# A change to a kernel

A Trainium2 kernel in raw Bass. Each change is traced through the code before it is run; then its result is given, and at the end why.

## The inputs

From the reference program:

~~~python
D_MODEL = 1024
BATCH = 1
SEQ = 512
DEPTH = 1
DEC_BATCH = 1
DEC_SEQ = 32
PAST_LEN = 256
CHUNK = 64
Q_BLOCK = 128
HG_HEADS = 4
HG_KDIM = 128
HG_VDIM = 128
HG_WIDTH = HG_HEADS * HG_KDIM
FOX_HEADS = 8
FOX_HEAD_DIM = 64
FOX_WIDTH = FOX_HEADS * FOX_HEAD_DIM
MIX_WIDTH = HG_WIDTH + FOX_WIDTH
IN_SPLITS = [HG_WIDTH, 2 * HG_WIDTH, 3 * HG_WIDTH, 4 * HG_WIDTH,
             4 * HG_WIDTH + FOX_WIDTH, 4 * HG_WIDTH + 2 * FOX_WIDTH, 4 * HG_WIDTH + 3 * FOX_WIDTH]
IN_COLS = 4 * HG_WIDTH + 3 * FOX_WIDTH + FOX_HEADS
N_EXPERTS = 16
N_GROUPS = 4
EXPERTS_PER_GROUP = N_EXPERTS // N_GROUPS
TOP_K = 2
D_EXPERT = 512
N_MOD = 6
FOX_F_BIAS_INIT = 3.0
EPS = 1e-6
kernel_name = 'hybrid_hgrn2_fox_moe_stream_step'
_drawn_inputs = setup_inputs
def setup_inputs(seed: int = 0) -> dict:
    key = jax.random.key(seed)
    ks = jax.random.split(key, 24)
    f32 = jnp.float32
    def nrm(k, shape, scale=1.0):
        return jax.random.normal(k, shape, f32) * scale
    d_in = D_MODEL ** -0.5
    return {
        'x_prompt': nrm(ks[0], (BATCH, SEQ, D_MODEL)),
        'x_sample': nrm(ks[1], (DEC_BATCH, DEC_SEQ, D_MODEL)),
        'cache_fox_k': nrm(ks[2], (DEPTH, DEC_BATCH, PAST_LEN, FOX_HEADS, FOX_HEAD_DIM)),
        'cache_fox_v': nrm(ks[3], (DEPTH, DEC_BATCH, PAST_LEN, FOX_HEADS, FOX_HEAD_DIM)),
        'cache_fox_logf': jax.nn.log_sigmoid(FOX_F_BIAS_INIT + nrm(ks[4], (DEPTH, DEC_BATCH, PAST_LEN, FOX_HEADS))),
        'state_hgrn': nrm(ks[5], (DEPTH, DEC_BATCH, HG_HEADS, HG_KDIM, HG_VDIM), 0.5),
        'c_prompt': nrm(ks[6], (BATCH, D_MODEL)),
        'c_sample': nrm(ks[7], (DEC_BATCH, D_MODEL)),
        'norm_mix_gain': 1.0 + nrm(ks[8], (DEPTH, D_MODEL), 0.02),
        'norm_ffn_gain': 1.0 + nrm(ks[9], (DEPTH, D_MODEL), 0.02),
        'w_ada': nrm(ks[10], (DEPTH, D_MODEL, N_MOD * D_MODEL), 0.5 * d_in),
        'b_ada': nrm(ks[11], (DEPTH, N_MOD * D_MODEL), 0.02),
        'w_in': nrm(ks[12], (DEPTH, D_MODEL, IN_COLS), d_in),
        'hg_lower_bounds': nrm(ks[13], (DEPTH, HG_WIDTH), 0.1),
        'hg_norm_gain': 1.0 + nrm(ks[14], (DEPTH, HG_WIDTH), 0.02),
        'fox_f_bias': FOX_F_BIAS_INIT + nrm(ks[15], (DEPTH, FOX_HEADS), 0.1),
        'fox_out_gain': 1.0 + nrm(ks[16], (DEPTH, FOX_WIDTH), 0.02),
        'w_out': nrm(ks[17], (DEPTH, MIX_WIDTH, D_MODEL), MIX_WIDTH ** -0.5),
        'w_router': nrm(ks[18], (D_MODEL, N_EXPERTS), d_in),
        'b_router': nrm(ks[19], (N_EXPERTS,), 0.01),
        'w_exp_gate': nrm(ks[20], (DEPTH, N_EXPERTS, D_MODEL, D_EXPERT), d_in),
        'w_exp_up': nrm(ks[21], (DEPTH, N_EXPERTS, D_MODEL, D_EXPERT), d_in),
        'w_exp_down': nrm(ks[22], (DEPTH, N_EXPERTS, D_EXPERT, D_MODEL), D_EXPERT ** -0.5),
        'final_norm_gain': 1.0 + nrm(ks[23], (D_MODEL,), 0.02),
    }
def setup_inputs(seed=0):
    import zlib
    import numpy as np
    out = dict(_drawn_inputs(seed))
    spreads = {}
    factors = {'state_hgrn': 8.0,
     'hg_norm_gain': 28.959,
     'fox_out_gain': 16.862,
     'final_norm_gain': 8.467,
     'norm_ffn_gain': 4.035}
    for name, (base, spread) in spreads.items():
        noise = np.random.default_rng([zlib.crc32(name.encode()), seed]).standard_normal(out[name].shape)
        drawn = base * np.exp(spread * noise) if base else spread * noise
        out[name] = jnp.asarray(drawn.astype(out[name].dtype))
    for name, factor in factors.items():
        out[name] = (out[name] * factor).astype(out[name].dtype)
    return out
~~~

## The kernel

This version passes the check below. Parts that the changes do not touch are left out, as marked.

~~~python
from contextlib import ExitStack
import concourse.bass as bass
from concourse import mybir
F32 = mybir.dt.float32
I32 = mybir.dt.int32
ALU = mybir.AluOpType
ACT = mybir.ActivationFunctionType
AX = mybir.AxisListType
P = 128
D = 1024
KT = D // P
SEQ, NDEC, PAST = 512, 32, 256
TOK = SEQ + NDEC
HALF = TOK // 2
NTILE = 5
ROWS = [P] * 4 + [NDEC]
HGH, HW = 4, 512
FH, FD = 8, 64
# ... lines 19 to 27 stand in the diff
NEG = -1e30
def wide(ap):
    return ap.unsqueeze(2).broadcast_to([P, NTILE, NE])
def levels(n):
    return [i for i, half in enumerate(LEVELS) if 2 * half <= n]
def bcast(ap, parts):
    return ap.partition_broadcast(parts)
def build(nc, a, out):
    ctx = ExitStack()
    with ctx:
        def sb(name, shape, dt=F32):
            return ctx.enter_context(nc.sbuf_tensor(name, shape, dt))
        def sem(name):
            return ctx.enter_context(nc.semaphore(name))
        W = sb("weights", [P, 12 * SLOT])
        x = sb("x", [P, NTILE, D])
        hT = sb("hT", [P, KT, TOK])
        R = sb("R", [P, 18560])
        ident = sb("ident", [P, P])
        cpad = sb("cpad", [P, KT, 32])
        st = sb("stats", [P, 160])
        bank = [ctx.enter_context(nc.psum_tensor(f"bank{i}", [P, 512], F32)) for i in range(8)]
        def view(t, off, *shape):
            n = 1
            for s in shape:
                n *= s
            v = t[:, off:off + n]
            if len(shape) == 2:
                v = v.rearrange("p (a b) -> p a b", b=shape[1])
            if len(shape) == 3:
                v = v.rearrange("p (a b c) -> p a b c", b=shape[1], c=shape[2])
            return v
# ... lines 60 to 125 left out
        h2_d = dram("h2_d", (TOK, D))
        y_d = dram("y_d", (2 * TOK, D))
# ... lines 128 to 158 left out
        for step, after in reversed(list(zip(range(-1, NTILE), (1, 4, 6, 8, 10, 11)))):
# ... lines 160 to 210 left out
        rank, before, last = {}, {}, {}
# ... lines 212 to 219 left out
        def taken(eng, name):
            who, n = rank[name]
            eng.wait_ge(read_out[who], n)
        order = {"act": [], "dve": []}
        def read(eng, name, ins):
            assert rank[name] == (eng, len(order[eng]) + 1), name
            order[eng].append(name)
            ins.then_inc(read_out[eng], 1)
# ... lines 228 to 282 left out
        s_rd = sem("routing_ready")
# ... lines 284 to 287 left out
        def vlink(dve, ins):
            steps["dve"] += 1
            ins.then_inc(s_dv, 1)
            dve.wait_ge(s_dv, steps["dve"])
# ... lines 292 to 317 left out
        for r, first in enumerate(("hT00", "hf00", "fk0")):
            for k in range(KT):
                lastuse[f"ada{r}_{k}"] = first if k < (2 if r == 0 else 4) else f"ada{r}"
# ... lines 321 to 330 left out
            eng.wait_ge(s_w[s], value)
        def wslot(name, width):
            s, _, n, _ = loads[name]
# ... lines 334 to 360 stand in the diff
        msk6 = view(R, 5904, NTILE + 1, NE)
        msk = msk6[:, 0:NTILE, :]
        cmps = [view(R, 320 * n, NTILE * NG, EPG, EPG) for n in range(2)]
        before4 = view(R, T0 + 160, EPG, EPG)
        gts = view(R, T0 + 240, NTILE, NE)
        t80 = [view(R, T0 + 320 + 80 * n, NTILE, NE) for n in range(6)]
        g20 = [view(R, T0 + 800 + 20 * n, NTILE, NG) for n in range(8)]
        brt = view(R, T0 + 960, NE)
        s5 = [view(R, T0 + 992 + 8 * n, NTILE) for n in range(6)]
        gA, gB = view(R, T0 + 912, NTILE), view(R, T0 + 920, NTILE)
        tri = view(R, T0 + 1072, P)
        ones = view(R, T0 + 1200, P)
# ... lines 373 to 393 stand in the diff
        fing = view(hflat, 2 * D, D)
        jk = view(hflat, 3 * D, D)
        s_ya = [sem(f"y_rows_in{i}") for i in range(NTILE)]
        s_ph3 = sem("final_in")
        s_ga = sem("higher_output_gated")
        s_gated = sem("combined_and_gated")
        s_comb = sem("residual_added")
# ... lines 401 to 413 stand in the diff
            dst = wexp(par)[piece // 2]
            src = (wg, wu, wd)[piece // 2][:, bass.ds(e, 1), :, :].rearrange("p o k f -> p (o k) f")
            ks = dst.shape[1] // 2
            ks = slice((piece % 2) * ks, (piece % 2 + 1) * ks)
            sp.dma_start(dst[:, ks, :], src[:, ks, :]).then_inc(s_we[par][place % 2], 16)
# ... lines 419 to 423 left out
        def _(sp):
# ... lines 425 to 429 left out
            for name, _, _ in ring:
# ... lines 431 to 441 left out
                elif name.startswith("wo"):
                    k = int(name[2])
                    sp.dma_start(wslot(name, D), w_out[:, 2 * k:2 * k + 2, :]).then_inc(s_w[s], 16)
# ... lines 445 to 447 left out
            def first_pieces(e, places, pieces):
                for place, piece in zip(places, pieces):
                    load_piece(sp, e, place, e, piece, recent.pop(0))
                    recent.append((s_we[e][place % 2], 16 * (place // 2 + 1)))
# ... lines 452 to 458 left out
            sp.wait_ge(s_x2, 2 * NTILE)
            first_pieces(1, (2, 3), (2, 3))
# ... lines 461 to 467 stand in the diff
                sp.dma_start(gateF[0:n, gi, :], bcast(mod_d[gi, 5 * D:6 * D], n)).then_inc(s_ph3, 16)
            sp.dma_start(fing, bcast(a["final_norm_gain"], P)).then_inc(s_ph3, 16)
            sp.wait_ge(s_rd, 1)
            def next_expert(par, e, uses):
# ... lines 472 to 481 stand in the diff
                    else:
                        before = (s_we[par][piece % 2], uses * 48 + 16 * (piece // 2))
                    load_piece(sp, par, piece, e, piece, before)
            with sp.Fori(1, NE // 3) as three:
# ... lines 486 to 494 stand in the diff
                sp.dma_start(yb[i][0:n, :], y_d[TOK + i * P:TOK + i * P + n, :]).then_inc(s_ya[i], 16)
            for i in range(NTILE):
# ... lines 497 to 508 left out
        def _(pool):
# ... lines 510 to 512 left out
            plink(pool, g.memset(ident[:], 0.0))
            g.affine_select(ident[:], ident[:], [[-1, P]], ALU.not_equal, 1.0, base=0,
                            channel_multiplier=1).then_inc(s_ident, 1)
            g.memset(cpad[:], 0.0).then_inc(s_cpad, 1)
            g.iota(ip, [[0, 32]], base=0, channel_multiplier=1)
            g.iota(it, [[1, 32]], base=0, channel_multiplier=0).then_inc(s_iota, 1)
# ... lines 519 to 537 left out
            for h in range(HGH):
                taken(pool, f"hq{h}1")
                g.tensor_scalar(qs[:, h, :], qs[:, h, :], float(P) ** -0.5, None, ALU.mult).then_inc(s_qs, 1)
# ... lines 541 to 593 left out
            def mask_future(q):
                blk = ckB[:, :, q * P:(q + 1) * P] if q < 4 else ckS[0:NDEC, :, PAST:]
                g.affine_select(blk, blk, [[0, FH], [-1, ROWS[q]]], ALU.is_ge, NEG, base=0,
                                channel_multiplier=1).then_inc(s_mask, 1)
# ... lines 598 to 617 left out
            for gi in range(2):
                n = P if gi == 0 else NDEC
                pool.dma_start(mod1[0:n, gi, :], bcast(mod_d[gi, SLOT:2 * SLOT], n)).then_inc(s_mod1, 16)
                pool.dma_start(mod2[0:n, gi, :], bcast(mod_d[gi, 4 * D:5 * D], n)).then_inc(s_mod1, 16)
            pool.dma_start(ngain, bcast(a["norm_ffn_gain"][0], P)).then_inc(s_mod1, 16)
            for n, q in enumerate(QT[1:]):
# ... lines 624 to 629 left out
            plink(pool, g.memset(tri, 1.0))
            g.affine_select(tri, tri, [[1, P]], ALU.is_gt, 0.0, base=0, channel_multiplier=-1)
# ... lines 632 to 638 stand in the diff
                       allow_small_or_imprecise_dtypes=True)
                ins = g.iota(entry[:, c * NTILE:(c + 1) * NTILE, 1], [[P, NTILE]], base=(c - 8) * TOK, channel_multiplier=1,
                             allow_small_or_imprecise_dtypes=True)
            ins.then_inc(s_rc, 1)
            def residual(i):
                n = ROWS[i]
                pool.wait_ge(s_x[i], 32)
                for c in range(2):
                    taken(pool, f"y{i}{c if i < 4 else 0}")
                    xs = x[0:n, i, c * 512:(c + 1) * 512]
                    g.tensor_tensor(xs, xs, gt[c][0:n, :], ALU.add).then_inc(s_x2, 1)
            def shift_h2(i):
                n, gi = ROWS[i], i // 4
                pool.wait_ge(s_h2a, i + 1)
                g.tensor_tensor(h2[i][0:n, :], h2[i][0:n, :], mod1[0:n, gi, D:2 * D], ALU.add).then_inc(s_h2, 1)
                pool.wait_ge(s_h2, i + 1)
                pool.dma_start(h2_d[i * P:i * P + n, :], h2[i][0:n, :]).then_inc(s_h2w[i % 2], 16)
# ... lines 656 to 658 left out
                shift_h2(i - 1)
            shift_h2(3)
# ... lines 661 to 699 stand in the diff
                g.tensor_tensor(x[0:n, i, :], x[0:n, i, :], ya[i][0:n, :], ALU.add).then_inc(s_comb, 1)
        @block.scalar
        def _(act):
            A = nc.scalar
            filled(act, "cT")
            act.wait_ge(s_cpad, 1)
            A.copy(gainT, bank[0][:, 16:24])
            read("act", "cT", A.activation(cpad[:, :, 0:2].rearrange("p k g -> p g k"),
                                           bank[0][:, 0:16].rearrange("p (g k) -> p g k", g=2), ACT.Silu))
            act.wait_ge(s_ident, 1)
            for i in range(NTILE):
# ... lines 711 to 714 left out
                A.activation(h1[0][0:n, :], x[0:n, i, :], ACT.Square, accum_out=st[0:n, i:i + 1]).then_inc(s_ss, 1)
            for i in range(NTILE):
                n = ROWS[i]
                for c in range(2):
                    filled(act, f"hT{i}{c}")
                    read("act", f"hT{i}{c}", A.copy(hT[:, 4 * c:4 * c + 4, i * P:i * P + n],
# ... lines 721 to 742 left out
            for h in range(HGH):
# ... lines 744 to 746 left out
                A.activation(ex, ex, ACT.Ln, bias=1.0).then_inc(s_ln, 1)
                act.wait_ge(s_kx, h + 1)
                A.activation(kk[:, h, :], fr, ACT.Exp).then_inc(s_kk, 1)
# ... lines 750 to 763 left out
            def exp_levels(i):
                n = ROWS[i]
                for lv in levels(n):
                    seen["lv"] += 1
                    act.wait_ge(s_lv, seen["lv"])
                    A.activation(X[i % 2][:, lv, :, 0:n], X[i % 2][:, lv, :, 0:n], ACT.Exp).then_inc(s_le, 1)
            def exp_ends(i):
                n = ROWS[i]
                act.wait_ge(s_ke, i + 1)
                A.activation(E[i % 2][:, :, 0:n], bb[:, :, i * P:i * P + n], ACT.Exp).then_inc(s_le, 1)
                A.activation(kE[i % 2][:, :, 0:n], kE[i % 2][:, :, 0:n], ACT.Exp).then_inc(s_le, 1)
# ... lines 775 to 777 left out
            A.activation(ssel[0:8, 0:TOK], ssel[0:8, 0:TOK], ACT.Ln, bias=1.0).then_inc(s_ln, 1)
# ... lines 779 to 803 left out
            def fox_squares(n_q):
# ... lines 805 to 809 left out
                A.activation(osq[0:n, :], foxo[0:n, q, :], ACT.Square, accum_out=st[0:n, 80 + n_q:81 + n_q]).then_inc(s_fq, 1)
# ... lines 811 to 838 left out
            for i in range(NTILE):
# ... lines 840 to 843 left out
                read("act", f"m{i}0", A.copy(hT[:, 0:4, i * P:i * P + n],
                                             bank[(0, 2)[i % 2]][:, :].rearrange("p (k t) -> p k t", k=4)[:, :, 0:n]))
            def square_x2(i):
                n = ROWS[i]
                act.wait_ge(s_x2, 2 * i + 2)
                A.activation(h2[i][0:n, :], x[0:n, i, :], ACT.Square, accum_out=st[0:n, 90 + i:91 + i]).then_inc(s_x2q, 1)
            def h2_turned(i):
# ... lines 851 to 853 left out
                for c in range(2):
                    filled(act, f"r{i}{c}")
                    read("act", f"r{i}{c}", A.copy(h2T[i % 2][:, 4 * c:4 * c + 4, 0:n],
# ... lines 857 to 859 left out
            for i in range(NTILE):
                h2_turned(i)
                if i + 2 < NTILE:
# ... lines 863 to 893 stand in the diff
                A.activation(ya[i][0:n, :], ya[i][0:n, :], ACT.Copy, scale=gA[0:n, i:i + 1]).then_inc(s_ga, 1)
            gate_a(0)
            gate_a(1)
            gate_a(2)
            for i in range(NTILE):
# ... lines 899 to 904 left out
                A.activation(jk[0:n, :], x[0:n, i, :], ACT.Square, accum_out=st[0:n, 100 + i:101 + i]).then_inc(s_fsq, 1)
        def route(dve, V):
            vlink(dve, V.memset(prb, 0.0))
            filled(dve, "lg")
            lb = bank[2][:, 0:NTILE * NE].rearrange("p (n e) -> p n e", e=NE)
            vlink(dve, V.tensor_copy(prb[:, 0:4, :], lb[:, 0:4, :]))
            read("dve", "lg", V.tensor_copy(prb[0:NDEC, 4, :], lb[0:NDEC, 4, :]))
# ... lines 912 to 920 left out
            def ranks(values, rk):
                n = values.shape[1]
                greater, equal = (c[:, 0:n] for c in cmps)
                other, own = (values.unsqueeze(d).broadcast_to([P, n, EPG, EPG]) for d in (2, 3))
                V.tensor_tensor(greater, other, own, ALU.is_gt)
                vlink(dve, V.tensor_tensor(equal, other, own, ALU.is_equal))
                vlink(dve, V.tensor_tensor(equal, equal, before4.unsqueeze(1).broadcast_to([P, n, EPG, EPG]), ALU.mult))
                vlink(dve, V.tensor_tensor(greater, greater, equal, ALU.add))
                vlink(dve, V.tensor_reduce(rk, greater, AX.X, ALU.add))
# ... lines 930 to 935 left out
            vlink(dve, V.tensor_reduce(g20[1].rearrange("p n g -> p (n g)"), t80[1].rearrange(fours, j=EPG), AX.X, ALU.add))
            ranks(g20[1], g20[2])
            vlink(dve, V.tensor_scalar(g20[3], g20[2], 0.0, None, ALU.is_equal))
            vlink(dve, V.tensor_tensor(msk4, msk4, g20[3].rearrange("p n g -> p (n g)").unsqueeze(2).broadcast_to([P, NTILE * NG, EPG]), ALU.mult))
            vlink(dve, V.memset(msk[32:64, 4, :], 0.0))
            V.memset(msk[64:128, 4, :], 0.0).then_inc(s_mk, 1)
            dve.wait_ge(s_mk, 1)
# ... lines 943 to 949 stand in the diff
            pb = bank[3][:, 0:NTILE * NE].rearrange("p (n e) -> p n e", e=NE)
            read("dve", "pos", V.tensor_tensor(t80[2], pb, tf[3].unsqueeze(1).broadcast_to([P, NTILE, NE]), ALU.add))
            taken(dve, "pos")
            vlink(dve, V.tensor_tensor(t80[2], t80[2], msk, ALU.mult))
            V.tensor_reduce(s5[4], t80[2], AX.X, ALU.max)
            vlink(dve, V.tensor_reduce(s5[5], t80[2], AX.X, ALU.add))
# ... lines 956 to 966 stand in the diff
                            entry.unsqueeze(2).broadcast_to([P, 2 * NTILE, MAXT + 2, 2]), ALU.mult).then_inc(s_oh, 1)
# ... lines 968 to 977 stand in the diff
            vlink(dve, V.tensor_reduce(s5[3], gts, AX.X, ALU.add))
            V.memset(s5[3][32:64, 4:5], 1.0)
# ... lines 980 to 982 left out
            vlink(dve, V.tensor_tensor(t80[3], t80[2], wide(s5[4]), ALU.is_equal))
            vlink(dve, V.tensor_tensor(t80[3], t80[3], gts, ALU.mult))
            V.tensor_reduce(gA, t80[3], AX.X, ALU.add)
            vlink(dve, V.tensor_tensor(t80[4], gts, t80[3], ALU.subtract))
            vlink(dve, V.tensor_reduce(gB, t80[4], AX.X, ALU.add))
        @block.vector
        def _(dve):
            V = nc.vector
            def rstd(y, ss, width):
                n, w = y.shape[0], y.shape[1]
                v, t = st[0:n, 110:110 + w], st[0:n, 118:118 + w]
                vlink(dve, V.tensor_scalar(v, ss, 1.0 / width, EPS, ALU.mult, ALU.add))
                yi = y.bitcast(I32)
                vlink(dve, V.tensor_scalar(yi, v.bitcast(I32), 1, None, ALU.logical_shift_right))
                vlink(dve, V.tensor_scalar(yi, yi, -1.0, float(0x5f3759df), ALU.mult, ALU.add))
# ... lines 998 to 1080 left out
            def end_exponents(i):
                n = ROWS[i]
                bt = bb[:, :, i * P:i * P + n]
                V.tensor_tensor(kE[i % 2][:, :, 0:n], bt[:, :, n - 1:n].broadcast_to([P, HGH, n]), bt, ALU.subtract).then_inc(s_ke, 1)
# ... lines 1085 to 1109 left out
            V.scalar_tensor_tensor(lf[0:8, SEQ + PAST:], cf[0:8, SEQ:TOK], 0.0, ssel[0:8, SEQ:TOK], ALU.min, ALU.subtract).then_inc(s_lf, 1)
# ... lines 1111 to 1113 left out
            V.tensor_scalar(cf[0:8, :], cf[0:8, :], -float(FD) ** 0.5, None, ALU.mult).then_inc(s_cf, 1)
# ... lines 1115 to 1234 left out
            for i in range(4):
                for c in range(2):
# ... lines 1237 to 1239 left out
                    read("dve", f"y{i}{c}", V.tensor_tensor(gt[c], bank[4 + (2 * i + c) % 4][:, :],
# ... lines 1241 to 1248 left out
            read("dve", "y40", ins)
            dve.wait_ge(s_x[4], 32)
            taken(dve, "y40")
            for c in range(2):
                xs = x[0:NDEC, 4, c * 512:(c + 1) * 512]
                V.tensor_tensor(xs, xs, gt[c][0:NDEC, :], ALU.add).then_inc(s_x2, 1)
            scale_h2(3)
            scale_h2(4)
# ... lines 1257 to 1295 stand in the diff
                A_, B_ = ya[i][0:n, :], yb[i][0:n, :]
                dve.wait_ge(s_ga, i + 1)
                vlink(dve, V.scalar_tensor_tensor(A_, B_, gB[0:n, i:i + 1], A_, ALU.mult, ALU.add))
                V.tensor_tensor(A_, A_, gateF[0:n, gi, :], ALU.mult).then_inc(s_gated, 1)
            def roots(first, stop):
                dve.wait_ge(s_fsq, stop)
                rstd(st[:, 105 + first:105 + stop], st[:, 100 + first:100 + stop], D)
# ... lines 1303 to 1315 left out
        def fox_values(pe, T, n_q, q, h, end=None):
# ... lines 1317 to 1329 left out
        def _(pe):
            T = nc.tensor
# ... lines 1332 to 1426 left out
            def attention(i):
# ... lines 1428 to 1439 left out
                for c, nm in enumerate(("Da", "Db")):
# ... lines 1441 to 1443 left out
                    for hh in range(2):
                        h = 2 * c + hh
                        for lv in range(2, 8):
                            for j in range(n // 32):
                                b = slice(32 * j, 32 * j + 32)
                                tb = slice(t0 + 32 * j, t0 + 32 * j + 32)
# ... lines 1450 to 1499 left out
            for n_q, q in enumerate(QT):
# ... lines 1501 to 1506 left out
                for h in range(FH + 1):
# ... lines 1508 to 1521 left out
                    if h:
# ... lines 1523 to 1526 left out
                        tb = chunk(bank[2 + h % 2])
# ... lines 1528 to 1575 left out
            for k in range(KT):
                for j in range(4):
                    ins = T.matmul(bank[4][32 * j:32 * j + 32, 0:256], hT[:, k, SEQ:], wslot(f"wo{k // 2}", D)[:, k % 2, j * 256:(j + 1) * 256],
                                   start=(k == 0), stop=(k == KT - 1))
# ... lines 1580 to 1588 left out
            ends = (NTILE + 1) * NE
            T.matmul(bank[3][:, 0:ends], tri, flat, start=True, stop=False)
            for j in range(1, NTILE + 1):
                ins = T.matmul(bank[3][:, j * NE:ends], ones, flat[:, 0:ends - j * NE], start=False, stop=(j == NTILE))
            end("pos", ins)
# ... lines 1594 to 1651 stand in the diff
_OUTS = [('y_prompt', (1, 512, 1024)), ('y_sample', (1, 32, 1024)), ('hgrn_state_prompt', (1, 1, 4, 128, 128)),
         ('fox_k_prompt', (1, 1, 512, 8, 64)), ('fox_v_prompt', (1, 1, 512, 8, 64)), ('fox_logf_prompt', (1, 1, 512, 8)),
# ... lines 1654 to 1673 left out
~~~

## The check

Each version is built for the chip and then run in the instruction-level simulator with its race detector on. The run must end, and the outputs must be finite and agree with the reference within bounds. A version can fail by a data race, a semaphore race, a deadlock, NaN or inf, wrong values, a read of memory that it has not written, or a refusal by the build. The simulator fills memory that was never written with NaN and refuses most reads of bytes that still belong to an earlier tile. The race detector takes semaphore waits and drains, with what follows from them, as order. Queue order serves between TensorE's matmuls and transposes, except in the row-tile case below; on another engine it does not order a compute instruction's write after an earlier compute instruction's read, whatever the distance. It also counts as data races, when nothing orders them, two engines on one PSUM bank and 32-partition quadrant, reads included; two matmuls from different row tiles of one tiling mode into one bank and quadrant; and two Pool instructions in which different Q7 cores both read or both write the same 16 partitions, the cores being counted from each operand's start partition. A wait on an engine's compute instruction covers its earlier compute instructions. Most reads of SBUF or PSUM bytes last written under another tensor's name are refused, padding included.

## Change 1, to the kernel above

~~~diff
--- before.py
+++ after.py
@@ -19,9 +19,10 @@
 NE, NG, EPG = 16, 4, 4
 DE = 512
 FT = DE // P
-ET = 64
+ET = 32
 CAPT = (TOK + ET - 1) // ET
-MAXT = NE + 2 * TOK // ET
+MAXT = 2 * NE + 2 * TOK // ET
+QD = D // 4
 EPS = 1e-6
 SLOT = 2048
 LEVELS = [64, 32, 16, 8, 4, 2, 1]
@@ -334,27 +335,25 @@
             return view(W, s * SLOT, n * SLOT // width, width)
         s_we = [[sem(f"expert_buffer{n}_{c}_in") for c in ("even", "odd")] for n in range(3)]
         s_released = sem("memory_released")
-        s_gath = sem("rows_gathered")
+        s_gath = [sem(f"rows_gathered{n}") for n in range(2)]
         s_idx = sem("index_copied")
-        s_xp = sem("rows_transposed")
-        s_xta = sem("xT_low_ready")
-        s_xtb = sem("xT_high_ready")
-        s_gu = sem("gate_up_half_done")
+        s_begun = sem("row_moves_begun")
+        s_xs = sem("rows_reordered")
+        s_xt = sem("xT_ready")
+        s_gu = sem("gate_up_done")
         s_sil = sem("silu_done")
         s_he = sem("hidden_ready")
-        s_begun = sem("transposes_begun")
-        s_ht = sem("hidden_transposed")
-        s_hc = sem("hiddenT_ready")
+        s_ht = sem("hiddenT_ready")
         s_yd = sem("down_done")
-        s_yea = sem("y_low_read")
-        s_yeb = sem("y_high_read")
-        s_yst = sem("y_stored")
-        xg = view(R, 0, D)
-        XT = view(R, D, KT, ET)
-        heT = view(R, D + 512, FT, ET)
-        hs = view(R, 2 * D, DE)
-        he = view(R, 2 * D + 512, DE)
-        ysb = view(R, 3 * D, D)
+        s_ye = sem("y_evicted")
+        s_yst = [sem(f"y_stored{n}") for n in range(2)]
+        xg = view(R, 0, 2 * QD)
+        xsort = view(R, 512, KT, ET)
+        XT = view(R, 768, KT, ET)
+        hs = view(R, 1024, P)
+        he = view(R, 1152, FT, ET)
+        heT = view(R, 1280, FT, ET)
+        ysb = view(R, 1408, 2 * QD)
         T0 = 4 * D
         prb = view(R, T0, NTILE, NE)
         sel = view(R, T0 + 80, NTILE, NE)
@@ -373,21 +372,24 @@
         tf = [view(R, T0 + 1328 + 16 * n, NE) for n in range(4)]
         cnt_i = view(R, T0 + 1392, NE).bitcast(I32)
         ntile_i = view(R, T0 + 1408, NE).bitcast(I32)
-        base_i = view(R, T0 + 1424, NE + 1).bitcast(I32)
-        idx1 = view(R, T0 + 1441, 1).bitcast(I32)
-        idx2 = view(R, T0 + 1442, 1).bitcast(I32)
+        base_i = view(R, T0 + 1424, NE + 3).bitcast(I32)
+        gather_rows = [view(R, T0 + 1210 + n, 1).bitcast(I32) for n in range(2)]
+        scatter_rows = [view(R, T0 + 1212 + n, 1).bitcast(I32) for n in range(2)]
+        quarter_i = view(R, T0 + 1214, 1).bitcast(I32)
+        quarter = view(R, T0 + 1443, 1)
+        quarter_out = view(R, T0 + 1215, 1)
         dst = view(R, T0 + 1444, 2 * NTILE)
         dst_i = view(R, T0 + 1454, 2 * NTILE).bitcast(I32)
         tile_i = view(R, T0 + 1072 - 32, 2 * NTILE).bitcast(I32)
         dst_r = view(R, T0 + 976, 2 * NTILE)
         dst_t = view(R, T0 + 1056, 2 * NTILE)
         entry = view(R, T0 + 1464, 2 * NTILE, 2)
-        iota_r = view(R, T0 + 1484, ET)
-        iota_t = view(R, T0 + 1548, MAXT + 2)
-        tseq = view(R, T0 + 1584, MAXT + 2, 2).bitcast(I32)
-        row_hot = view(R, 640, 2 * NTILE, ET)
-        tile_hot = view(R, 1280, 2 * NTILE, MAXT + 2)
-        tile_entry = view(R, 1664, 2 * NTILE, MAXT + 2, 2)
+        iota_r = view(R, T0 + 1484, P)
+        iota_t = view(R, T0 + 1484 + P, MAXT + 2)
+        tseq = view(R, T0 + 1072, MAXT + 2, 2).bitcast(I32)
+        row_hot = view(R, 640, 2 * NTILE, P)
+        tile_hot = view(R, 1920, 2 * NTILE, MAXT + 2)
+        tile_entry = view(R, 2600, 2 * NTILE, MAXT + 2, 2)
         ya = [view(W, 6 * SLOT + n * D, D) for n in range(NTILE)]
         yb = [view(W, 6 * SLOT + (NTILE + n) * D, D) for n in range(NTILE)]
         gateF = view(hflat, 0, 2, D)
@@ -401,13 +403,16 @@
         s_fsq = sem("final_square")
         s_fin = sem("final_ready")
         s_out = [sem(f"y_out{i}") for i in range(2)]
-        wg = a["w_exp_gate"].rearrange("l e (k p) f -> p (l e) k f", p=P)
-        wu = a["w_exp_up"].rearrange("l e (k p) f -> p (l e) k f", p=P)
-        wd = a["w_exp_down"].rearrange("l e (k p) f -> p (l e) k f", p=P)
+        wg = a["w_exp_gate"].rearrange("l e (p k) f -> p (l e) k f", p=P)
+        wu = a["w_exp_up"].rearrange("l e (p k) f -> p (l e) k f", p=P)
+        wd = a["w_exp_down"].rearrange("l e (p k) f -> p (l e) k f", p=P)
         wmem = [(W, 0), (W, 6 * SLOT), (R, 18560 - 6 * SLOT)]
         def wexp(par):
             t, b = wmem[par]
             return (view(t, b, KT, DE), view(t, b + 2 * SLOT, KT, DE), view(t, b + 4 * SLOT, FT, D))
+        def wpair(par):
+            t, b = wmem[par]
+            return view(t, b, 2, KT, DE)
         def load_piece(sp, par, place, e, piece, two_before):
             if two_before:
                 sp.wait_ge(*two_before)
@@ -461,7 +466,7 @@
             filled(sp, "lg")
             first_pieces(1, (4, 5), (4, 5))
             both(sp, s_h2w)
-            sp.wait_ge(s_gath, 16)
+            sp.wait_ge(s_gath[0], 16)
             first_pieces(2, range(3, 6), (0, 1, 2))
             for gi in range(2):
                 n = P if gi == 0 else NDEC
@@ -472,10 +477,10 @@
                 done = sp.value_load(base_i[0:1, bass.ds(e - 2, 1)], min_val=1, max_val=MAXT)
                 for piece in range(6):
                     if piece == 0:
-                        sp.wait_ge(s_gu, done * 2)
+                        sp.wait_ge(s_gu, done)
                         sp.sem_inc(s_released, 1)
                     if piece == 4:
-                        sp.wait_ge(s_yd, done)
+                        sp.wait_ge(s_yd, done + 1)
                         sp.sem_inc(s_released, 1)
                     if piece < 2:
                         before = (s_we[par - 1][piece], uses * 48 + 48 if par else uses * 48)
@@ -486,9 +491,10 @@
                 for par in range(3):
                     next_expert(par, three * 3 + par, three)
             next_expert(0, NE - 1, NE // 3)
-            total = sp.value_load(base_i[0:1, NE:NE + 1], min_val=NE, max_val=MAXT)
-            sp.wait_ge(s_yd, total)
-            sp.wait_ge(s_yst, total * 16 + 16)
+            pairs = sp.value_load(base_i[0:1, NE + 1:NE + 2], min_val=NE, max_val=MAXT // 2)
+            for n in range(2):
+                sp.wait_ge(s_yst[n], pairs * 16)
+                sp.sem_inc(s_released, 1)
             def load_y(i):
                 n = ROWS[i]
                 sp.dma_start(ya[i][0:n, :], y_d[i * P:i * P + n, :]).then_inc(s_ya[i], 16)
@@ -632,7 +638,8 @@
             g.memset(msk6[:, NTILE, :], 0.0)
             plink(pool, g.memset(before4, 1.0))
             g.affine_select(before4, before4, [[1, EPG], [-1, EPG]], ALU.is_gt, 0.0, base=0, channel_multiplier=0)
-            g.iota(iota_r, [[1, ET]], base=0, channel_multiplier=0, allow_small_or_imprecise_dtypes=True)
+            g.iota(iota_r, [[0, P // ET], [1, ET]], base=0, channel_multiplier=0, allow_small_or_imprecise_dtypes=True)
+            g.iota(quarter_i, [[0, 1]], base=0, channel_multiplier=1)
             g.iota(iota_t, [[1, MAXT + 2]], base=0, channel_multiplier=0, allow_small_or_imprecise_dtypes=True)
             for c in range(2):
                 g.iota(entry[:, c * NTILE:(c + 1) * NTILE, 0], [[P, NTILE]], base=0, channel_multiplier=1,
@@ -661,39 +668,59 @@
             pool.wait_ge(s_h2s, 1)
             pool.dma_start(h2_d[SEQ:TOK, :], h2[4][0:NDEC, :]).then_inc(s_h2w[0], 16)
             pool.wait_ge(s_rd, 1)
-            total = pool.value_load(base_i[0:1, NE:NE + 1], min_val=NE, max_val=MAXT)
+            later_pairs = pool.value_load(base_i[0:1, NE + 2:NE + 3], min_val=NE - 1, max_val=MAXT // 2 - 1)
             both(pool, s_h2w)
-            pool.dma_start(ysb[0:1, :], h2_d[0:1, :]).then_inc(s_yst, 16)
-            last_token, last_y = pool.to_reg(TOK - 1), pool.to_reg(2 * TOK - 1)
-            gathers, scatters = pool.alloc_register("gathers"), pool.alloc_register("scatters")
-            pool.reg_mov(gathers, 0)
-            pool.reg_mov(scatters, 1)
-            def gather():
-                pool.reg_add(gathers, gathers, 1)
-                pool.indirect_dma_start(xg[0:ET], None, h2_d, bass.IndirectOffsetOnAxis(ap=idx1[0:ET], axis=0),
-                                        bounds_check=last_token, oob_is_err=False).then_inc(s_gath, 16)
-            g.tensor_copy(idx1[0:ET], tseq[0:ET, 0, 0:1]).then_inc(s_idx, 1)
-            pool.wait_ge(s_idx, 1)
-            gather()
-            pool.wait_ge(s_xp, 1)
-            g.tensor_copy(idx1[0:ET], tseq[0:ET, 1, 0:1]).then_inc(s_idx, 1)
-            pool.wait_ge(s_idx, 2)
-            gather()
-            with pool.Fori(0, total) as t:
-                pool.wait_ge(s_xp, t + 2)
-                g.tensor_copy(idx1[0:ET], tseq[0:ET, bass.ds(t + 2, 1), 0]).then_inc(s_idx, 1)
-                pool.wait_ge(s_idx, t * 2 + 3)
-                gather()
-                pool.wait_ge(s_yst, t * 16 + 16)
-                g.tensor_copy(idx2[0:ET], tseq[0:ET, bass.ds(t, 1), 1]).then_inc(s_idx, 1)
-                pool.wait_ge(s_idx, t * 2 + 4)
-                pool.wait_ge(s_yea, t + 2)
-                pool.wait_ge(s_yeb, t + 2)
-                pool.reg_add(scatters, scatters, 1)
-                pool.indirect_dma_start(y_d, bass.IndirectOffsetOnAxis(ap=idx2[0:ET], axis=0), ysb[0:ET], None,
-                                        bounds_check=last_y, oob_is_err=False).then_inc(s_yst, 16)
-            pool.wait_ge(s_gath, pool.snap(gathers, min_val=1, max_val=MAXT + 2) * 16)
-            pool.wait_ge(s_yst, pool.snap(scatters, min_val=1, max_val=MAXT + 1) * 16)
+            last_quarter, last_y = pool.to_reg(4 * TOK - 1), pool.to_reg(8 * TOK - 1)
+            h2_quarters = h2_d.rearrange("t (g d) -> (t g) d", g=4)
+            y_quarters = y_d.rearrange("t (g d) -> (t g) d", g=4)
+            def gather(par):
+                pool.sem_inc(s_begun, 1)
+                pool.indirect_dma_start(xg[:, par * QD:(par + 1) * QD], None, h2_quarters,
+                                        bass.IndirectOffsetOnAxis(ap=gather_rows[par], axis=0),
+                                        bounds_check=last_quarter, oob_is_err=False).then_inc(s_gath[par], 16)
+            def scatter(par):
+                pool.sem_inc(s_begun, 1)
+                pool.indirect_dma_start(y_quarters, bass.IndirectOffsetOnAxis(ap=scatter_rows[par], axis=0),
+                                        ysb[:, par * QD:(par + 1) * QD], None,
+                                        bounds_check=last_y, oob_is_err=False).then_inc(s_yst[par], 16)
+            for n in range(2):
+                g.tensor_copy(gather_rows[n], tseq[:, n, 0:1]).then_inc(s_idx, 1)
+                pool.wait_ge(s_idx, n + 1)
+                gather(n)
+            def next_gather(u, par):
+                pool.wait_ge(s_xs, u * 2 + (par + 1))
+                g.tensor_copy(gather_rows[par], tseq[:, bass.ds(u * 2 + (par + 2), 1), 0]).then_inc(s_idx, 1)
+            def next_scatter(u, par):
+                if not isinstance(u, int):
+                    pool.wait_ge(s_yst[par], u * 16)
+                g.tensor_copy(scatter_rows[par], tseq[:, bass.ds(u * 2 + par, 1), 1]).then_inc(s_idx, 1)
+                pool.wait_ge(s_ye, u * 2 + (par + 2))
+            for par in range(2):
+                next_gather(0, par)
+                pool.wait_ge(s_idx, par + 3)
+                gather(par)
+            for par in range(2):
+                next_gather(1, par)
+                pool.wait_ge(s_idx, 2 * par + 5)
+                gather(par)
+                next_scatter(0, par)
+                pool.wait_ge(s_idx, 2 * par + 6)
+                scatter(par)
+            with pool.Fori(1, later_pairs) as u:
+                for par in range(2):
+                    next_gather(u + 1, par)
+                    pool.wait_ge(s_idx, u * 4 + (2 * par + 5))
+                    gather(par)
+                    next_scatter(u, par)
+                    pool.wait_ge(s_idx, u * 4 + (2 * par + 6))
+                    scatter(par)
+            for par in range(2):
+                next_scatter(later_pairs, par)
+                pool.wait_ge(s_idx, later_pairs * 4 + (par + 5))
+                scatter(par)
+            for n in range(2):
+                pool.wait_ge(s_gath[n], later_pairs * 16 + 32)
+                pool.wait_ge(s_yst[n], later_pairs * 16 + 16)
             for i in range(NTILE):
                 n = ROWS[i]
                 pool.wait_ge(s_gated, i + 1)
@@ -863,31 +890,32 @@
                     square_x2(i + 2)
             act.wait_ge(s_lx, 1)
             A.activation(prb, prb, ACT.Exp).then_inc(s_lex, 1)
-            def xt_low():
-                A.copy(XT[:, 0:4, :], bank[0][:, 0:4 * ET].rearrange("p (k t) -> p k t", k=4)).then_inc(s_xta, 1)
             act.wait_ge(s_rd, 1)
-            act.sem_inc(s_yea, 1)
-            total = act.value_load(base_i[0:1, NE:NE + 1], min_val=NE, max_val=MAXT)
-            act.wait_ge(s_xp, 1)
-            xt_low()
-            def silu(t, c):
-                act.wait_ge(s_gu, t * 2 + (c + 1))
-                A.activation(hs[ET:2 * ET, c * 256:(c + 1) * 256], bank[2 + c][0:ET, 0:256], ACT.Silu).then_inc(s_sil, 1)
-            def y_low(t):
-                act.wait_ge(s_yd, t)
-                act.wait_ge(s_yst, t * 16)
-                A.copy(ysb[0:ET, 0:512], bank[6][0:ET, :]).then_inc(s_yea, 1)
-            silu(0, 0)
-            silu(0, 1)
-            act.wait_ge(s_xp, 2)
-            xt_low()
-            with act.Fori(1, total) as t:
-                silu(t, 0)
-                y_low(t)
-                silu(t, 1)
-                act.wait_ge(s_xp, t + 2)
-                xt_low()
-            y_low(total)
+            act.sem_inc(s_ye, 1)
+            total = act.value_load(base_i[0:1, NE:NE + 1], min_val=2 * NE, max_val=MAXT)
+            later_pairs = act.value_load(base_i[0:1, NE + 2:NE + 3], min_val=NE - 1, max_val=MAXT // 2 - 1)
+            def silu(t):
+                act.wait_ge(s_gu, t + 1)
+                A.activation(hs, bank[2][:, 0:P], ACT.Silu).then_inc(s_sil, 1)
+            def y_out(n, place):
+                act.wait_ge(s_yd, n + 1)
+                A.copy(ysb[:, bass.ds(place * QD, QD)], bank[6][:, 0:QD]).then_inc(s_ye, 1)
+            silu(0)
+            for t in range(1, 5):
+                silu(t)
+                if t > 2:
+                    act.wait_ge(s_yst[(t + 1) % 2], 16)
+                y_out(t, (t + 1) % 2)
+            with act.Fori(5, total) as t:
+                silu(t)
+                act.wait_ge(s_yst[0], (t - 1) // 2 * 16)
+                act.wait_ge(s_yst[1], (t - 2) // 2 * 16)
+                y_out(t, (t + 1) % 2)
+            for n in range(2):
+                act.wait_ge(s_yst[n], later_pairs * 16)
+            y_out(total, (total + 1) % 2)
+            act.wait_ge(s_ye, total + 1)
+            act.sem_inc(s_ye, 1)
             def gate_a(i):
                 n = ROWS[i]
                 act.wait_ge(s_ya[i], 32)
@@ -943,7 +971,7 @@
             filled(dve, "pos")
             vlink(dve, V.tensor_scalar(cnt_i, bank[3][:, NTILE * NE:(NTILE + 1) * NE], float(ET - 1), None, ALU.add))
             vlink(dve, V.tensor_scalar(cnt_i, cnt_i, -ET, None, ALU.bitwise_and))
-            vlink(dve, V.tensor_scalar(tf[1], cnt_i, 1.0 / ET, 1.0, ALU.mult, ALU.max))
+            vlink(dve, V.tensor_scalar(tf[1], cnt_i, 1.0 / ET, 2.0, ALU.mult, ALU.max))
             vlink(dve, V.tensor_tensor_scan(tf[2], tf[1], tf[1], 0.0, ALU.add, ALU.bypass))
             vlink(dve, V.tensor_tensor(tf[3], tf[2], tf[1], ALU.subtract))
             vlink(dve, V.tensor_scalar(tf[3], tf[3], float(ET), 1.0, ALU.mult, ALU.add))
@@ -956,11 +984,14 @@
             V.tensor_scalar(dst[:, 0:NTILE], s5[4], -1.0, None, ALU.add)
             vlink(dve, V.scalar_tensor_tensor(dst[:, NTILE:], s5[5], -1.0, s5[4], ALU.add, ALU.subtract))
             vlink(dve, V.tensor_copy(dst_i, dst))
-            vlink(dve, V.tensor_scalar(tile_i, dst_i, 6, None, ALU.arith_shift_right))
+            V.tensor_scalar(quarter_i, quarter_i, 5, None, ALU.arith_shift_right)
+            vlink(dve, V.tensor_scalar(tile_i, dst_i, 5, None, ALU.arith_shift_right))
+            V.tensor_copy(quarter, quarter_i)
             vlink(dve, V.tensor_copy(dst_t, tile_i))
             vlink(dve, V.scalar_tensor_tensor(dst_r, dst_t, -float(ET), dst, ALU.mult, ALU.add))
-            V.tensor_tensor(row_hot, iota_r.unsqueeze(1).broadcast_to([P, 2 * NTILE, ET]),
-                            dst_r.unsqueeze(2).broadcast_to([P, 2 * NTILE, ET]), ALU.is_equal)
+            V.tensor_scalar(quarter_out, quarter, float(32 * TOK), None, ALU.add)
+            V.tensor_tensor(row_hot, iota_r.unsqueeze(1).broadcast_to([P, 2 * NTILE, P]),
+                            dst_r.unsqueeze(2).broadcast_to([P, 2 * NTILE, P]), ALU.is_equal)
             vlink(dve, V.tensor_tensor(tile_hot, iota_t.unsqueeze(1).broadcast_to([P, 2 * NTILE, MAXT + 2]),
                                        dst_t.unsqueeze(2).broadcast_to([P, 2 * NTILE, MAXT + 2]), ALU.is_equal))
             V.tensor_tensor(tile_entry, tile_hot.unsqueeze(3).broadcast_to([P, 2 * NTILE, MAXT + 2, 2]),
@@ -968,10 +999,13 @@
             V.tensor_copy(ntile_i[0:1, :], tf[1][0:1, :])
             V.memset(base_i[0:1, 0:1], 0)
             vlink(dve, V.tensor_copy(base_i[0:1, 1:NE + 1], tf[2][0:1, :]))
+            vlink(dve, V.tensor_scalar(base_i[0:1, NE + 1:NE + 2], tf[2][0:1, NE - 1:NE], 1.0, None, ALU.add))
+            vlink(dve, V.tensor_scalar(base_i[0:1, NE + 1:NE + 2], base_i[0:1, NE + 1:NE + 2], 1, None, ALU.arith_shift_right))
+            vlink(dve, V.tensor_scalar(base_i[0:1, NE + 2:NE + 3], base_i[0:1, NE + 1:NE + 2], -1.0, None, ALU.add))
             filled(dve, "tab")
-            tb = bank[5][0:ET, 0:2 * (MAXT + 2)].rearrange("p (t c) -> p t c", c=2)
-            V.tensor_copy(tseq[0:ET, :, 0], tb[:, :, 0])
-            read("dve", "tab", V.tensor_scalar(tseq[0:ET, :, 1], tb[:, :, 1], float(8 * TOK), None, ALU.add))
+            tb = bank[5][:, 0:2 * (MAXT + 2)].rearrange("p (t c) -> p t c", c=2)
+            V.tensor_scalar(tseq[:, :, 0], tb[:, :, 0], 4.0, quarter, ALU.mult, ALU.add)
+            read("dve", "tab", V.tensor_scalar(tseq[:, :, 1], tb[:, :, 1], 4.0, quarter_out, ALU.mult, ALU.add))
             taken(dve, "tab")
             dve.sem_inc(s_rd, 1)
             vlink(dve, V.tensor_tensor(gts, prb, msk, ALU.mult))
@@ -1257,39 +1291,32 @@
             dve.wait_ge(s_h2a, NTILE)
             V.tensor_tensor(h2[4][0:NDEC, :], h2[4][0:NDEC, :], mod1[0:NDEC, 1, D:2 * D], ALU.add).then_inc(s_h2s, 1)
             route(dve, V)
-            def xt_high():
-                V.tensor_copy(XT[:, 4:8, :], bank[1][:, 0:4 * ET].rearrange("p (k t) -> p k t", k=4)).then_inc(s_xtb, 1)
-            def hidden(t, c):
-                dve.wait_ge(s_sil, t * 2 + (c + 1))
-                fs = slice(c * 256, (c + 1) * 256)
-                V.tensor_tensor(he[0:ET, fs], hs[ET:2 * ET, fs], bank[2 + c][ET:2 * ET, 0:256], ALU.mult).then_inc(s_he, 1)
-            def hidden_t(t, c):
-                dve.wait_ge(s_ht, t * 2 + (c + 1))
-                V.tensor_copy(heT[:, 2 * c:2 * c + 2, :], bank[4 + c][:, 0:2 * ET].rearrange("p (f t) -> p f t", f=2)).then_inc(s_hc, 1)
             dve.wait_ge(s_rd, 1)
-            dve.sem_inc(s_yeb, 1)
-            total = dve.value_load(base_i[0:1, NE:NE + 1], min_val=NE, max_val=MAXT)
-            dve.wait_ge(s_xp, 1)
-            xt_high()
-            def y_high(t):
-                dve.wait_ge(s_yd, t)
-                dve.wait_ge(s_yst, t * 16)
-                V.tensor_copy(ysb[0:ET, 512:1024], bank[6][ET:2 * ET, :]).then_inc(s_yeb, 1)
-            hidden(0, 0)
-            hidden(0, 1)
-            hidden_t(0, 0)
-            dve.wait_ge(s_xp, 2)
-            xt_high()
-            hidden_t(0, 1)
-            with dve.Fori(1, total) as t:
-                hidden(t, 0)
-                y_high(t)
-                hidden(t, 1)
-                hidden_t(t, 0)
-                dve.wait_ge(s_xp, t + 2)
-                xt_high()
-                hidden_t(t, 1)
-            y_high(total)
+            dve.sem_inc(s_he, 1)
+            total = dve.value_load(base_i[0:1, NE:NE + 1], min_val=2 * NE, max_val=MAXT)
+            def reorder_rows(t, place):
+                dve.wait_ge(s_gath[0], t // 2 * 16 + 16)
+                if not isinstance(t, int) or t:
+                    dve.wait_ge(s_gath[1], (t + 1) // 2 * 16)
+                V.tensor_copy(xsort, xg[:, bass.ds(place * QD, QD)].rearrange("p (r b) -> p b r", b=KT)).then_inc(s_xs, 1)
+                dve.wait_ge(s_xs, t + 1)
+            def turn_rows(t):
+                V.transpose(XT.rearrange("p b r -> p (b r)"), xsort.rearrange("p b r -> p (b r)")).then_inc(s_xt, 1)
+                dve.wait_ge(s_xt, t + 1)
+            reorder_rows(0, 0)
+            turn_rows(0)
+            reorder_rows(1, 1)
+            with dve.Fori(0, total) as t:
+                dve.wait_ge(s_gu, t + 1)
+                turn_rows(t + 1)
+                dve.wait_ge(s_sil, t + 1)
+                V.tensor_tensor(he.rearrange("p b r -> p r b"), hs.rearrange("p (r b) -> p r b", b=FT),
+                                bank[2][:, P:2 * P].rearrange("p (r b) -> p r b", b=FT), ALU.mult).then_inc(s_he, 1)
+                reorder_rows(t + 2, t % 2)
+                dve.wait_ge(s_he, t + 2)
+                dve.wait_ge(s_yd, t + 1)
+                V.transpose(heT.rearrange("p b r -> p (b r)"), he.rearrange("p b r -> p (b r)")).then_inc(s_ht, 1)
+                dve.wait_ge(s_ht, t + 1)
             dve.wait_ge(s_ph3, 48)
             def combine(i):
                 n, gi = ROWS[i], i // 4
@@ -1594,58 +1621,49 @@
             begin("tab")
             pe.wait_ge(s_oh, 1)
             for j in range(2 * NTILE):
-                ins = T.matmul(bank[5][0:ET, 0:2 * (MAXT + 2)], row_hot[:, j, :], tile_entry[:, j, :, :].rearrange("p t c -> p (t c)"),
+                ins = T.matmul(bank[5][:, 0:2 * (MAXT + 2)], row_hot[:, j, :], tile_entry[:, j, :, :].rearrange("p t c -> p (t c)"),
                                start=(j == 0), stop=(j == 2 * NTILE - 1))
             end("tab", ins)
-            def transpose_rows():
+            pe.wait_ge(s_rd, 1)
+            taken(pe, "tab")
+            pe.sem_inc(s_yd, 1)
+            def gate_up(par, t):
+                W2 = wpair(par)
+                pe.wait_ge(s_xt, t + 1)
+                pe.wait_ge(s_he, t + 1)
                 for k in range(KT):
-                    ins = T.transpose(bank[k // 4][:, (k % 4) * ET:(k % 4 + 1) * ET], xg[0:ET, k * P:(k + 1) * P], ident[0:ET, 0:ET])
-                ins.then_inc(s_xp, 1)
-            def transpose_hidden(t, c):
-                pe.wait_ge(s_he, t * 2 + (c + 1))
-                pe.sem_inc(s_begun, 1)
-                for f in range(2):
-                    ins = T.transpose(bank[4 + c][:, f * ET:(f + 1) * ET], he[0:ET, (2 * c + f) * P:(2 * c + f + 1) * P],
-                                      ident[0:ET, 0:ET])
-                ins.then_inc(s_ht, 1)
-            taken(pe, "tab")
-            pe.wait_ge(s_rd, 1)
-            pe.wait_ge(s_gath, 16)
-            transpose_rows()
-            def expert(par, e, loads_done):
-                Wg, Wu, Wd = wexp(par)
+                    for j in range(4):
+                        ins = T.matmul(bank[2][32 * j:32 * j + 32, 0:2 * P].rearrange("p (w f) -> p w f", w=2), XT[:, k, :],
+                                       W2[:, :, k, j * P:(j + 1) * P], start=(k == 0), stop=(k == KT - 1))
+                ins.then_inc(s_gu, 1)
+            def down(par, n):
+                Wd = wexp(par)[2]
+                pe.wait_ge(s_ht, n)
+                pe.wait_ge(s_ye, n)
+                for f in range(FT):
+                    for j in range(4):
+                        ins = T.matmul(bank[6][32 * j:32 * j + 32, 0:QD], heT[:, f, :], Wd[:, f, j * QD:(j + 1) * QD],
+                                       start=(f == 0), stop=(f == FT - 1))
+                ins.then_inc(s_yd, 1)
+            def expert(par, e, loads_done, first=False):
                 for c in range(2):
                     pe.wait_ge(s_we[par][c], loads_done)
-                nt = pe.value_load(ntile_i[0:1, bass.ds(e, 1)], min_val=1, max_val=CAPT)
+                nt = pe.value_load(ntile_i[0:1, bass.ds(e, 1)], min_val=2, max_val=CAPT)
                 base = pe.value_load(base_i[0:1, bass.ds(e, 1)], min_val=0, max_val=MAXT)
-                with pe.Fori(0, nt) as i:
-                    t = base + i
-                    pe.wait_ge(s_xta, t + 1)
-                    pe.wait_ge(s_xtb, t + 1)
-                    for c in range(2):
-                        for k in range(KT):
-                            for half, w in enumerate((Wg, Wu)):
-                                ins = T.matmul(bank[2 + c][ET * half:ET * half + ET, 0:256], XT[:, k, :],
-                                               w[:, k, c * 256:(c + 1) * 256], start=(k == 0), stop=(k == KT - 1))
-                        ins.then_inc(s_gu, 1)
-                    transpose_hidden(t, 0)
-                    pe.wait_ge(s_gath, t * 16 + 32)
-                    pe.sem_inc(s_begun, 1)
-                    transpose_rows()
-                    transpose_hidden(t, 1)
-                    pe.wait_ge(s_yea, t + 1)
-                    pe.wait_ge(s_yeb, t + 1)
-                    for f in range(FT):
-                        if f % 2 == 0:
-                            pe.wait_ge(s_hc, t * 2 + (f // 2 + 1))
-                        for half in range(2):
-                            ins = T.matmul(bank[6][ET * half:ET * half + ET, :], heT[:, f, :],
-                                           Wd[:, f, half * 512:(half + 1) * 512], start=(f == 0), stop=(f == FT - 1))
-                    ins.then_inc(s_yd, 1)
-            with pe.Fori(0, NE // 3) as three:
+                gate_up(par, base)
+                if not first:
+                    down((par + 2) % 3, base)
+                with pe.Fori(1, nt) as i:
+                    gate_up(par, base + i)
+                    down(par, base + i)
+            for par in range(3):
+                expert(par, par, 48, first=(par == 0))
+            with pe.Fori(1, NE // 3) as three:
                 for par in range(3):
                     expert(par, three * 3 + par, three * 48 + 48)
             expert(0, NE - 1, (NE // 3 + 1) * 48)
+            total = pe.value_load(base_i[0:1, NE:NE + 1], min_val=2 * NE, max_val=MAXT)
+            down(0, total)
 _INS = ['x_prompt', 'x_sample', 'cache_fox_k', 'cache_fox_v', 'cache_fox_logf', 'state_hgrn', 'c_prompt', 'c_sample',
         'norm_mix_gain', 'norm_ffn_gain', 'w_ada', 'b_ada', 'w_in', 'hg_lower_bounds', 'hg_norm_gain', 'fox_f_bias',
         'fox_out_gain', 'w_out', 'w_router', 'b_router', 'w_exp_gate', 'w_exp_up', 'w_exp_down', 'final_norm_gain']
~~~

### Trace

1. Hunks in order.
   - ET 64 to 32, so CAPT = 17 and MAXT = 32 + 1088//32 = 66; QD = 256.
   - Semaphores are renamed and split. New R views: xg 0..512, xsort 512..768, XT 768..1024, hs, he, heT, ysb 1408..1920.
   - Index views: base_i grows to 19 words; gather_rows, scatter_rows, quarter_i and quarter_out go to T0+1210..1215; quarter to T0+1443; tseq to T0+1072; iota_r is 128 wide; row_hot widens in place, tile_hot and tile_entry move.
   - Weights become "(p k)"; wpair is new.
   - SP: new thresholds and a pair count.
   - Pool: quarter_i iota; gathers and scatters of quarter rows in two parities.
   - ScalarE: silu and y_out on banks 2 and 6.
   - VectorE: quarter arithmetic, then 32x32 transposes in place of PE ones.
   - PE: four column tiles per matmul group; down trails gate_up by one tile.

2. Does the weight layout match the new transposes? Partition 32g+r of `xg` holds columns 256g..256g+255 of row r. `rearrange("p (r b) -> p b r", b=KT)` and a 32x32 block transpose put x[tok, 256g+8r+b] at XT[32g+r, b, tok]. The "(p k)" load puts weight row 8p+k at (p, k), and with p = 32g+r that is the same index. Hidden: gate column 128j+4r+b lands in heT[32j+r, b], and wd row is 4p+k. Both agree.

3. Are the column tiles legal? Each matmul has K = 128 and writes 32j..32j+31 of bank 2 or 6, with `start=(k == 0)` once per quadrant. The PSUM page makes the zero region bank by written quadrant, so the four groups do not clear each other.

4. Do the tile counters line up? s_he, s_ye and s_yd each start with one `sem_inc`.
   - gate_up(0) needs s_xt 1 and s_he 1. For t = 1 it needs s_he 2, raised after tile 0's product, so hs and bank 2 are free.
   - down(n) handles tile n-1, needs s_ye n, and raises s_yd to n+1, which y_out(n) awaits. heT for tile t awaits s_yd t+1, so down(t) has read the old contents.
   - y_out(5) writes place 0, tile 4; tile 2 must be scattered, and `(t - 1) // 2 * 16` = 32 means two scatters of parity 0. y_out(6) awaits parity 1 at 32, tiles 1 and 3. Correct.
   - Last trip: with total odd, pairs = (total+1)/2 and the last scatter awaits s_ye 2*pairs+1 = total+2, supplied by the final `act.sem_inc(s_ye, 1)`. With total even it awaits total+1.
   - Gathers per parity are pairs+1, matching `later_pairs * 16 + 32`. The last gather awaits s_xs 2*pairs, at most total+1, while VectorE reaches total+2. No cycle appears.

5. Does the index reach fit? 2*pairs+1 is at most 67, and tseq has 68 entries. row_hot ends at 1920, tile_hot at 2600, tile_entry at 3960, below T0 = 4096. iota_t ends at T0+1680, below msk6 at T0+1808.

6. What do T0+1072 and T0+1210..1215 overlap? `tri = view(R, T0 + 1072, P)` covers 1072..1199 and `ones = view(R, T0 + 1200, P)` covers 1200..1327. tseq takes 1072..1207. It is written after `filled(dve, "tab")`, later than "pos", so tri and ones are dead by then. gather_rows and scatter_rows are first written after `pool.wait_ge(s_rd, 1)`, also later. quarter_out is written on VectorE after "pos".

7. And quarter_i at T0+1214? It is column 14 of `ones`. Its first writer is Pool setup: `g.iota(quarter_i, [[0, 1]], base=0, channel_multiplier=1)`, before `ins.then_inc(s_rc, 1)`. Its reader is `V.tensor_scalar(quarter_i, quarter_i, 5, None, ALU.arith_shift_right)`, after `filled(dve, "pos")`. The pos group is `T.matmul(bank[3][:, j * NE:ends], ones, flat[:, 0:ends - j * NE], ...)`. So the iota value has to live across the whole use of ones, in the same word of every partition.

8. Can the two coexist? The fill of ones stands in lines left out, but either order fails.
   - Fill first, iota after: column 14 holds integers 0..127, as fp32 near-zero subnormals.
   - Iota first, fill after: quarter_i becomes 0x3f800000 >> 5, about 33 million, so the row numbers are all beyond the bounds checks and no y row is stored.
   The lines from the tri memset through the s_rc increment are all printed and contain no fill of ones, so the first order is likelier.

9. Follow the first order. ones is lhsT, so column 14 makes output partition 14. There bank 3 gets no sums from earlier tiles, and its counts in columns 80..95 are zero. On partition 14 cnt_i = 31 & -32 = 0, tf[1] = max(0, 2) = 2 for every expert, and base = 64e. Partition 0 keeps true counts, so base_i, ntile_i and the loop trips stay right; no hang follows.

10. Tokens 14, 142, 270, 398 and 526 thus get slots from base 64e plus an in-tile position, ten entries. True bases follow padded counts: 68 rows per expert on average, about 96 slots. Most wrong slots therefore already belong to another row. The table matmul then sums two entries: a destination of roughly (c + c' - 8)*544 + a + b, which is negative and names neither row. Both y rows go unstored. An entry landing in padding runs through the wrong expert instead.

11. What reads the missing rows? `sp.dma_start(ya[i][0:n, :], y_d[i * P:i * P + n, :])` and the yb load read all of y_d. The only printed writers of y_d are the scatters, so skipped rows are never-written DRAM, filled with NaN. How a negative row number is treated by the bounds check is not shown; it could also be reported as out of bounds.

12. Weighing. Synchronisation and layouts hold on the printed lines. The certain fault is quarter_i sharing column 14 of ones while both are live. Wrong routing for partition 14 follows on every schedule. The forecast is NaN from y rows never scattered, with an out-of-bounds or unwritten-read report next and merely wrong finite values after that.

Verdict before the run: it produces NaN or inf (chance of passing: 4 in 100).

### Result

The version produced NaN or inf.

~~~text
NonfiniteError: y_d has 2048 nan elements, 1.5625%
~~~

## Trying a fix

Steps 7 to 11 found it: `quarter_i` shares column 14 of `ones`. The 2048 NaN elements are 1.5625% of one 128-row `y_d` load, two unscattered rows. The repair writes `quarter_i` only after "pos", on VectorE, from partition numbers already in `entry[:, 0, 0:1]`, needing no new space.

~~~diff
--- before.py
+++ after.py
@@ -640,5 +640,4 @@
             g.affine_select(before4, before4, [[1, EPG], [-1, EPG]], ALU.is_gt, 0.0, base=0, channel_multiplier=0)
             g.iota(iota_r, [[0, P // ET], [1, ET]], base=0, channel_multiplier=0, allow_small_or_imprecise_dtypes=True)
-            g.iota(quarter_i, [[0, 1]], base=0, channel_multiplier=1)
             g.iota(iota_t, [[1, MAXT + 2]], base=0, channel_multiplier=0, allow_small_or_imprecise_dtypes=True)
             for c in range(2):
@@ -984,4 +983,5 @@
             V.tensor_scalar(dst[:, 0:NTILE], s5[4], -1.0, None, ALU.add)
             vlink(dve, V.scalar_tensor_tensor(dst[:, NTILE:], s5[5], -1.0, s5[4], ALU.add, ALU.subtract))
+            V.tensor_copy(quarter_i, entry[:, 0, 0:1])
             vlink(dve, V.tensor_copy(dst_i, dst))
             V.tensor_scalar(quarter_i, quarter_i, 5, None, ALU.arith_shift_right)
~~~

With `ones` intact through "pos", partition 14 gets the true bases and every slot names one row. The added copy converts exact integers 0 to 127; the following `vlink` orders it before the shift. No `s_rc` wait stands between "pos" and the use of `iota_r`, so the existing wait must precede the new read of `entry`. The remaining risk is a race or wrong value hidden behind the NaN; a pass is likelier. Chance of passing: 79 in 100.

The patched version passed the check.

The patched version passed, which confirms that `quarter_i` in column 14 of `ones` was the fault; it was not run on a chip. The patch cures it and gives up only the Pool iota, replaced by one VectorE copy from `entry`. The two hunks were not tested apart. In the forecast, "every slot names one row" is too wide: a padding slot names token row 0 for the gather and a row past `last_y` for the scatter, which the bounds check skips. The wait that orders the new read of `entry` after the Pool iotas stands in left-out lines; the passing run, with the race detector on, reported no race there.

## Why change 1 failed

The rule comes from the code: `ones = view(R, T0 + 1200, P)` is a matmul operand until "pos" ends, so nothing may be written into its 128 columns between its fill and that point. Before the change the small index views `idx1` and `idx2` lay at T0+1441 and T0+1442, outside `ones`, and were first written after `s_rd`.

A chip would misroute the same tokens, because the bytes are the same; stale `y_d` rows would be finite or not (not run).

The trace in hindsight. Steps 7 to 9 decided it, and they hold. Step 8 left the order of the fill and the iota open, because the fill of `ones` is in left-out lines. The result settles it: had the fill come last, `quarter_i` would be 0x3f800000 >> 5 = 33292288, every scatter would be skipped and whole loads would be NaN. Step 11 also left open how the bounds check treats a negative row; since the run reported NaN in `y_d` and no address error, those writes were likely dropped. Which two rows they were remains unnamed. The patched version bears the cause out: it leaves the view where it was and moves only its first write to after "pos".

To carry over. When a change places a new small view inside a scratch area, check that the span from the new view's first write to its last read does not overlap the span from an overlapped view's first write to its last read, counting setup writes that come long before the value is used.
